# A change to a kernel

A Trainium2 kernel in Tile for eight cores. Each change is traced through the code before it is run; then its result is given, and at the end why.

## The inputs

From the reference program:

~~~python
D_MODEL = 1024
BATCH = 1
SEQ = 512
DEPTH = 1
ATTN_HEADS = 8
KV_HEADS = 2
HEAD_DIM = 64
GQA_GROUP = ATTN_HEADS // KV_HEADS
ATTN_WIDTH = ATTN_HEADS * HEAD_DIM
KV_WIDTH = KV_HEADS * HEAD_DIM
WINDOW = 128
ATTN_BLOCK = 128
ROPE_DIM = HEAD_DIM // 4
ROPE_THETA = 500000.0
RNN_WIDTH = D_MODEL // 2
RNN_HEADS = 8
RNN_HEAD_DIM = RNN_WIDTH // RNN_HEADS
CONV_WIDTH = 4
LRU_C = 8.0
MIX_WIDTH = ATTN_WIDTH + RNN_WIDTH
IN_WIDTH = ATTN_WIDTH + 2 * KV_WIDTH + 2 * RNN_WIDTH
PEER_HEADS = 8
PEER_N_KEYS = 128
PEER_N_EXPERTS = PEER_N_KEYS * PEER_N_KEYS
PEER_HALF_DIM = 128
PEER_TOPK = 16
PEER_CHUNK = 128
ALPHA = (2.0 * DEPTH) ** 0.25
BETA = (8.0 * DEPTH) ** -0.25
EPS = 1e-5
kernel_name = "hymba_hawk_swa_sink_peer_deepnorm"
_first_inputs = setup_float32
_narrow_inputs = setup_float32
~~~

The reference program's inputs, by name, type and shape, before any split over the cores:

~~~text
x: bfloat16 [1, 512, 1024]
w_in: bfloat16 [1024, 1792]
b_in: bfloat16 [1792]
attn_sinks: bfloat16 [8]
conv_w: bfloat16 [4, 512]
conv_b: bfloat16 [512]
gate_a_w: bfloat16 [8, 64, 64]
gate_a_b: bfloat16 [512]
gate_x_w: bfloat16 [8, 64, 64]
gate_x_b: bfloat16 [512]
lru_lambda: bfloat16 [512]
norm_attn_g: bfloat16 [512]
norm_rnn_g: bfloat16 [512]
w_out: bfloat16 [1024, 1024]
b_out: bfloat16 [1024]
ln1_g: bfloat16 [1024]
ln1_b: bfloat16 [1024]
peer_w_q: bfloat16 [1024, 2048]
peer_keys_1: bfloat16 [128, 128]
peer_keys_2: bfloat16 [128, 128]
peer_u: bfloat16 [16384, 1024]
peer_v: bfloat16 [16384, 1024]
ln2_g: bfloat16 [1024]
ln2_b: bfloat16 [1024]
~~~

## The kernel

This version passes the check below.

~~~python
import numpy as np
import ml_dtypes
import concourse.bass as bass
from concourse import mybir
from concourse.kernels.custom_comms.mesh import (
    tile_mesh_allgather_device,
    tile_mesh_alltoall_device,
)
AX = ("core_a", "core_b", "hbm")
GROUPS = [list(range(8))]
BF = mybir.dt.bfloat16
F32 = mybir.dt.float32
I32 = mybir.dt.int32
ACT = mybir.ActivationFunctionType
OP = mybir.AluOpType
AXL = mybir.AxisListType
ALPHA = 2.0 ** 0.25
EPS = 1e-5
NEG = -3.0e38
TC = 32
NCH = 2
CAND = [(0, 1, 16), (1, 1, 8), (2, 1, 5), (3, 1, 4), (4, 1, 3), (5, 3, 2), (8, 8, 1)]
NC_ = 50
def input_shard_spec():
    return {
        "conv_w": (None, AX),
        "conv_b": (AX,),
        "gate_a_w": (AX, None, None),
        "gate_x_w": (AX, None, None),
        "gate_a_b": (AX,),
        "gate_x_b": (AX,),
        "lru_lambda": (AX,),
        "attn_sinks": (AX,),
        "peer_u": (AX, None),
        "peer_v": (AX, None),
    }
def _consts():
    cb = np.zeros((128, 928), np.float32)
    cb[:, 0:128] = np.eye(128)
    q = np.arange(128)[:, None]
    k = np.arange(256)[None, :]
    diff = 128 + q - k
    cb[:, 128:384] = np.where((diff >= 0) & (diff < 128), 0.0, -1e30)
    cb[:, 672:928] = np.repeat(127 - np.arange(128), 2)[None, :]
    pp = np.arange(128)
    for b in (0, 64):
        for i in range(8):
            cb[b + i + 8, 384 + b + i] = 1.0
            cb[b + i, 384 + b + i + 8] = 1.0
    cb[:, 512:544] = pp[:, None] % 16 == np.arange(32)[None, :] // 2
    hi = np.float32(np.float32(ALPHA).astype(ml_dtypes.bfloat16))
    cb[0:64, 544:608] = np.eye(64) * hi
    cb[0:64, 608:672] = np.eye(64) * (ALPHA - hi)
    pos = np.arange(512, dtype=np.float32)
    inv = np.float32(500000.0) ** (-np.arange(0, 16, 2, dtype=np.float32) / np.float32(16))
    ang = (pos[:, None] * inv[None, :]).astype(np.float32)
    cos, sin = np.cos(ang).T, np.sin(ang).T
    cf = np.zeros((128, 1280), np.float32)
    cf[:, 0:512] = 1.0
    for b in (0, 64):
        cf[b:b + 8, 0:512] = cos
        cf[b + 8:b + 16, 0:512] = cos
        cf[b:b + 8, 512:1024] = -sin
        cf[b + 8:b + 16, 512:1024] = sin
    cf[:, 1024:1152] = 0.5 * (pp[:, None] % 64 == pp[None, :] % 64)
    cf[:, 1152:1280] = 0.25 * (pp[:, None] % 32 == pp[None, :] % 32)
    ci = np.tile((127 - np.arange(128)).astype(np.int32)[None, :], (128, 1))
    return cb.astype(ml_dtypes.bfloat16), cf, ci
def kernel(tc, ins, outs):
    nc = tc.nc
    out = outs[0]
    cb_np, cf_np, ci_np = _consts()
    cb_d = nc.inline_tensor(cb_np, "const_b")
    cf_d = nc.inline_tensor(cf_np, "const_f")
    ci_d = nc.inline_tensor(ci_np, "const_i")
    with tc.sbuf_pool(name="p", bufs=1) as P, tc.psum_pool(name="ps", bufs=8) as PS, \
            tc.sbuf_pool(name="x", bufs=1) as X, \
            tc.sbuf_pool(name="w", bufs=2) as WK, tc.tile_pool(name="d", bufs=1, space=bass.MemoryType.DRAM) as DR:
        bump = [0]
        def XF(shape, dtype, name):
            n = int(np.prod(shape[1:])) * (2 if dtype == BF else 4)
            o = bump[0]
            bump[0] = o + (n + 31) // 32 * 32
            assert bump[0] <= 65536, bump
            return X.tile(shape, dtype, name=name, offset=o)
        def XO(shape, dtype, name, kb):
            return X.tile(shape, dtype, name=name, offset=kb * 1024)
        def ps(shape, dtype=F32):
            return PS.tile(shape, dtype, name="b", tag="b")
        H = slice(64, 128)
        L = slice(0, 64)
        msched = tc.manual_schedule()
        msched.__enter__()
        wz = P.tile([128, 512], BF, name="wz")
        nc.vector.memset(wz[:], 0.0)
        ones = P.tile([1, 512], BF, name="ones")
        vec = P.tile([128, 8], BF, name="vec")
        cw = P.tile([64, 4], BF, name="cw")
        gw = P.tile([128, 2, 64], BF, name="gw")
        sink = P.tile([128, 1], BF, name="sink")
        vrow = P.tile([24, 128], BF, name="vrow")
        idt = P.tile([128, 128], BF, name="idt")
        ident = idt[:]
        x_sb = XF([128, 4, 1024], BF, "x_sb")
        wB = XF([128, 8, 2, 64], BF, "wB")
        wA = XF([128, 8, 3, 64], BF, "wA")
        xT = XF([128, 8, 512], BF, "xT")
        cf = XF([128, 1024], F32, "cf")
        t1 = XF([128, 512], BF, "t1")
        t2 = XF([128, 512], BF, "t2")
        brow = XF([1, 64], BF, "brow")
        assert bump[0] <= 32768, bump
        bump[0] = 32768
        nc.vector.memset(ones[:], 1.0)
        nc.vector.memset(cf[:, 0:512], 1.0)
        nc.vector.memset(cf[:, 512:1024], 0.0)
        negs = P.tile([128, 2 * NC_], F32, name="negs")
        nc.vector.memset(negs[:], NEG)
        blk = P.tile([128, 128], BF, name="blk")
        nc.vector.memset(blk[:], 0.0)
        nc.vector.memset(blk[0:64, 0:64], 1.0)
        nc.vector.memset(blk[H, 64:128], 1.0)
        onesS = P.tile([128, 128], BF, name="onesS")
        nc.vector.memset(onesS[:], 1.0 / 1024)
        epsc = P.tile([128, 1], F32, name="epsc")
        nc.vector.memset(epsc[:], EPS)
        def vload(q, i, nme):
            q.dma_start(out=vec[H, i:i + 1], in_=ins[nme].rearrange("(p o) -> p o", o=1), allow_slow_non_contiguous=True)
        xv = ins["x"].rearrange("b (n p) d -> p (b n) d", p=128)
        win = ins["w_in"].rearrange("(n p) c -> p n c", p=128)
        bin2 = ins["b_in"].rearrange("(o c) -> o c", o=1)
        nc.sync.dma_start(out=x_sb[:, 0, :], in_=xv[:, 0, :])
        nc.sync.dma_start(out=x_sb[:, 1, :], in_=xv[:, 1, :])
        pid = nc.sync.partition_id()
        kvg = nc.s_assert_within(pid >> 2, 0, 1)
        gpid = nc.gpsimd.partition_id()
        gkvg = nc.s_assert_within(gpid >> 2, 0, 1)
        vload(nc.scalar, 3, "lru_lambda")
        nc.scalar.dma_start(out=idt[:], in_=cb_d[:, 0:128])
        nc.scalar.dma_start(out=x_sb[:, 2, :], in_=xv[:, 2, :])
        nc.scalar.dma_start(out=x_sb[:, 3, :], in_=xv[:, 3, :])
        cb = P.tile([128, 544], BF, name="cb")
        maskc = cb[:, 0:256]
        perm = cb[:, 256:384]
        sel = cb[:, 384:416]
        alphaI = [cb[0:64, 416 + 64 * i:480 + 64 * i] for i in range(2)]
        for t, g, c in ((wB, 0, pid * 64 + 768), (wB, 1, pid * 64 + 1280), (wA, 0, pid * 64),
                        (wA, 1, kvg * 64 + 512), (wA, 2, kvg * 64 + 640)):
            nc.sync.dma_start(out=t[:, :, g, :], in_=win[:, :, bass.ds(c, 64)])
            if t is wA and g == 1:
                nc.sync.dma_start(out=cb[:], in_=cb_d[:, 128:672])
        bcol = P.tile([128, 2], BF, name="bcol")
        binc = ins["b_in"].rearrange("(p o) -> p o", o=1)
        for ps_, i, c in ((slice(0, 64), 0, gpid * 64 + 768), (H, 0, gpid * 64 + 1280), (slice(0, 64), 1, gpid * 64),
                          (H, 1, gkvg * 64 + 512)):
            nc.gpsimd.dma_start(out=bcol[ps_, i:i + 1], in_=binc[bass.ds(c, 64), :], allow_slow_non_contiguous=True)
            if i == 0 and ps_ is H:
                nc.gpsimd.dma_start(out=cw[:], in_=ins["conv_w"].rearrange("j c -> c j"), allow_slow_non_contiguous=True)
        for b in (0, 64):
            nc.gpsimd.dma_start(out=cf[b:b + 16, :], in_=cf_d[b:b + 16, 0:1024])
        nc.gpsimd.dma_start(out=brow[:], in_=bin2[:, bass.ds(gkvg * 64 + 640, 64)])
        nc.gpsimd.dma_start(out=sink[:], in_=ins["attn_sinks"].rearrange("(o c) -> o c", o=1).broadcast_to([128, 1]))
        for i, nme in enumerate(("conv_b", "gate_a_b", "gate_x_b")):
            vload(nc.sync, i, nme)
        nc.sync.dma_start(out=gw[H, 0, :], in_=ins["gate_a_w"].rearrange("o i j -> (o i) j"))
        nc.sync.dma_start(out=gw[H, 1, :], in_=ins["gate_x_w"].rearrange("o i j -> (o i) j"))
        wo = XO([128, 8, 1024], BF, "wo", 64)
        wov = ins["w_out"].rearrange("(h r p) d -> h p r d", h=2, p=64)
        nc.sync.dma_start(out=wo[0:64], in_=wov[0])
        nc.sync.dma_start(out=wo[H], in_=wov[1])
        nc.sync.dma_start(out=vrow[0:8, 0:64], in_=ins["norm_attn_g"].rearrange("(r p) -> r p", p=64))
        nc.sync.dma_start(out=vrow[0:8, 64:128], in_=ins["norm_rnn_g"].rearrange("(r p) -> r p", p=64))
        nc.sync.dma_start(out=vrow[8:16, :], in_=ins["ln1_g"].rearrange("(r p) -> r p", p=128))
        nc.sync.dma_start(out=vrow[16:24, :], in_=ins["ln1_b"].rearrange("(r p) -> r p", p=128))
        x_own = P.tile([64, 1024], BF, name="x_own")
        bro = P.tile([1, 1024], BF, name="bro")
        xo = ins["x"].rearrange("b t d -> (b t) d")
        nc.sync.dma_start(out=x_own[:], in_=xo[bass.ds(pid * 64, 64), :])
        nc.sync.dma_start(out=bro[:], in_=ins["b_out"].rearrange("(o c) -> o c", o=1))
        kn = P.tile([128, 2, 128], BF, name="kn")
        pairs = P.tile([128, 128], F32, name="pairs")
        pair4 = pairs[:]
        ci = P.tile([128, 128], I32, name="ci")
        wqv = ins["peer_w_q"].rearrange("(n p) c -> p n c", p=128)
        wqs = [XO([128, 2, 2048], BF, f"wq{i}", o) for i, o in enumerate((80, 88, 32, 40))]
        uv = ins["peer_u"].rearrange("(j p) d -> p j d", p=128)
        vv = ins["peer_v"].rearrange("(j p) d -> p j d", p=128)
        us = [XO([128, 4, 1024], BF, f"u{i}", o) for i, o in enumerate((96, 104, 0, 8))]
        vs = [XO([128, 4, 1024], BF, f"v{i}", 32 + 8 * i) for i in range(4)]
        uT = P.tile([128, 8, 2048], BF, name="uT")
        def uload(i, q=nc.sync):
            q.dma_start(out=us[i][:], in_=uv[:, 4 * i:4 * i + 4, :])
        def wqload(i, a=0, b=2, q=nc.sync):
            q.dma_start(out=wqs[i][:, a:b, :], in_=wqv[:, 2 * i + a:2 * i + b, :])
        uload(0)
        nc.sync.dma_start(out=us[1][:, 0:2], in_=uv[:, 4:6, :])
        lam = P.tile([128, 10], F32, name="lam")
        nc.scalar.activation(lam[H, 0:1], vec[H, 3:4], ACT.Abs)
        nc.scalar.activation(lam[H, 1:2], lam[H, 0:1], ACT.Exp, scale=-1.0)
        nc.scalar.activation(lam[H, 2:3], lam[H, 1:2], ACT.Ln, bias=1.0)
        nc.scalar.activation(lam[H, 8:9], lam[H, 2:3], ACT.Gelu_apprx_tanh)
        wps = ps([128, 512])
        for i in range(7):
            nc.tensor.matmul(wps[:], wz[:, 0:128], wz[:], start=True, stop=True)
        for n in range(4):
            t = ps([128, 8, 128], BF)
            for k in range(8):
                nc.tensor.transpose(t[:, k, :], x_sb[:, n, k * 128:(k + 1) * 128], ident)
            if n == 3:
                nc.vector.tensor_copy(xT[:, 0:4, n * 128:(n + 1) * 128], t[:, 0:4, :])
                nc.scalar.copy(xT[:, 4:8, n * 128:(n + 1) * 128], t[:, 4:8, :])
            else:
                nc.vector.tensor_copy(xT[:, :, n * 128:(n + 1) * 128], t[:])
        cdiag = XF([64, 4, 64], BF, "cdiag")
        for j in range(4):
            nc.gpsimd.tensor_tensor(cdiag[:, j, :], ident[0:64, 0:64], cw[:, j:j + 1].broadcast_to([64, 64]), OP.mult)
        cst = P.tile([128, 8], F32, name="cst")
        nc.gpsimd.tensor_copy(cst[H, 0:1], vec[H, 0:1])
        nc.gpsimd.tensor_scalar(cst[H, 1:3], vec[H, 1:3], 0.5, None, OP.mult)
        nc.gpsimd.tensor_scalar(lam[H, 3:4], vec[H, 3:4], -1.0, 0.0, OP.mult, OP.max)
        nc.gpsimd.tensor_tensor(lam[H, 4:5], lam[H, 2:3], lam[H, 3:4], OP.add)
        nc.gpsimd.tensor_scalar(cst[H, 3:4], lam[H, 4:5], 4.0, None, OP.mult)
        nc.gpsimd.tensor_scalar(cst[H, 4:5], lam[H, 4:5], -4.0, None, OP.mult)
        nc.gpsimd.tensor_copy(cst[L, 0:5], cst[H, 0:5])
        nc.gpsimd.tensor_copy(gw[L, :, :], gw[H, :, :])
        sinkf = P.tile([128, 1], F32, name="sinkf")
        nc.gpsimd.tensor_copy(sinkf[:], sink[:])
        def zpass(w):
            t = ps([128, 512])
            for k in range(8):
                nc.tensor.matmul(t[:], w(k), xT[:, k, :], start=(k == 0), stop=(k == 7))
            return t
        bcf = P.tile([128, 2], F32, name="bcf")
        nc.vector.tensor_copy(bcf[:], bcol[:])
        zB = zpass(lambda k: wB[:, k].rearrange("p g c -> p (g c)"))
        xpad = XF([64, 515], BF, "xpad")
        nc.vector.memset(xpad[:, 0:3], 0.0)
        nc.scalar.activation(xpad[:, 3:515], zB[0:64, :], ACT.Identity, bias=bcf[0:64, 0:1])
        gel = XF([128, 256], F32, "gel")
        halves = ((H, slice(0, 256)), (L, slice(256, 512)))
        for p_, c_ in halves:
            nc.scalar.activation(gel[p_, :], zB[H, c_], ACT.Gelu_apprx_tanh, bias=bcf[H, 0:1])
        nc.scalar.activation(lam[H, 9:10], lam[H, 0:1], ACT.Exp, scale=-1.0)
        zA = zpass(lambda k: wA[:, k, 0:2].rearrange("p g c -> p (g c)"))
        qraw = XF([128, 512], BF, "qraw")
        nc.vector.tensor_scalar(qraw[:], zA[:], bcf[:, 1:2], None, OP.add)
        nc.vector.scalar_tensor_tensor(t1[:], zA[:], bcf[:, 1:2], cf[:, 0:512], OP.add, OP.mult)
        psc = ps([128, 256])
        for p_, c_ in halves:
            for j in range(4):
                nc.tensor.matmul(psc[p_, :], cdiag[:, j, :], xpad[:, c_.start + j:c_.stop + j], start=(j == 0), stop=(j == 3))
        zR = ps([128, 512])
        nc.tensor.matmul(zR[:], perm, qraw[:], start=True, stop=True)
        xcb = XF([128, 256], BF, "xcb")
        nc.scalar.activation(xcb[:], psc[:], ACT.Identity, bias=cst[:, 0:1])
        xc = XF([128, 256], F32, "xc")
        nc.scalar.activation(xc[:], psc[:], ACT.Identity, bias=cst[:, 0:1])
        psv = ps([128, 4, 64])
        def vproj(n):
            for k in range(8):
                nc.tensor.matmul(psv[:, n, :], xT[:, k, n * 128:(n + 1) * 128], wA[:, k, 2, :], start=(k == 0), stop=False)
            nc.tensor.matmul(psv[:, n, :], ones[:, 0:128], brow[:], start=False, stop=True)
        vproj(0)
        psg = ps([128, 2, 256])
        for g in range(2):
            for p_, _ in halves:
                nc.tensor.matmul(psg[p_, g, :], gw[p_, g, :], xcb[p_, :], start=True, stop=True)
        qk = XF([128, 512], BF, "qk")
        kT = XF([64, 512], BF, "kT")
        nc.vector.tensor_tensor(t2[:], zR[:], cf[:, 512:1024], OP.mult)
        nc.vector.tensor_add(qk[:], t1[:], t2[:])
        nc.vector.tensor_copy(kT[:], qk[H, :])
        mixT = P.tile([128, 512], BF, name="mixT")
        th = XF([128, 2, 256], F32, "th")
        for g in range(2):
            nc.scalar.activation(th[:, g, :], psg[:, g, :], ACT.Tanh, bias=cst[:, 1 + g:2 + g], scale=0.5)
        ix = XF([128, 256], F32, "ix")
        vtok = XF([128, 4, 64], BF, "vtok")
        vproj(1)
        psS = [ps([128, 2, 256]) for _ in range(2)]
        for i in range(2):
            nc.tensor.matmul(psS[i][:], ident, maskc.unsqueeze(1).broadcast_to([128, 2, 256]), start=True, stop=False)
        for n in range(4):
            o = psS[n // 2][:, n % 2, :]
            q = qk[0:64, n * 128:(n + 1) * 128]
            if n == 0:
                nc.tensor.matmul(o[:, 128:256], q, kT[:, 0:128], start=False, stop=False)
            else:
                nc.tensor.matmul(o, q, kT[:, (n - 1) * 128:(n + 1) * 128], start=False, stop=(n % 2 == 1))
        for n in range(2, 4):
            vproj(n)
        vcol = P.tile([128, 24], F32, name="vcol")
        av = XF([128, 256], F32, "av")
        nc.scalar.activation(av[:], th[:, 0, :], ACT.Exp, bias=cst[:, 4:5], scale=cst[:, 4:5])
        ty = XF([128, 256], F32, "ty")
        nc.scalar.activation(ty[:], th[:, 0, :], ACT.Tanh, bias=cst[:, 3:4], scale=cst[:, 3:4])
        nc.scalar.copy(vtok[:], psv[:])
        a2 = XF([128, 256], F32, "a2")
        nc.gpsimd.tensor_tensor(a2[:], av[:], av[:], OP.mult)
        nc.gpsimd.tensor_tensor(ix[:], th[:, 1, :], xc[:], OP.mult)
        nc.gpsimd.tensor_tensor(ix[:], ix[:], xc[:], OP.add)
        mx = P.tile([128, 4], F32, name="mx")
        m = P.tile([128, 4], F32, name="m")
        negm = P.tile([128, 4], F32, name="negm")
        pr = XF([128, 4, 256], BF, "pr")
        den = P.tile([128, 4], F32, name="den")
        es = P.tile([128, 4], F32, name="es")
        rden = P.tile([128, 4], F32, name="rden")
        for g in range(2):
            a = slice(2 * g, 2 * g + 2)
            if g == 0:
                nc.vector.tensor_reduce(mx[:, 0:1], psS[0][:, 0, 128:256], AXL.X, OP.max)
                nc.vector.tensor_reduce(mx[:, 1:2], psS[0][:, 1, :], AXL.X, OP.max)
            else:
                nc.vector.tensor_reduce(mx[:, 2:4], psS[1][:], AXL.X, OP.max)
            nc.vector.tensor_scalar(m[:, a], mx[:, a], 0.125, sinkf[:], OP.mult, OP.max)
            nc.vector.tensor_scalar(negm[:, a], m[:, a], -1.0, None, OP.mult)
        for g in range(2):
            a = slice(2 * g, 2 * g + 2)
            for n in (2 * g, 2 * g + 1):
                lo = 128 if n == 0 else 0
                nc.scalar.activation(pr[:, n, lo:256], psS[g][:, n % 2, lo:256], ACT.Exp, bias=negm[:, n:n + 1], scale=0.125,
                                     accum_out=den[:, n:n + 1])
            nc.scalar.activation(es[:, a], negm[:, a], ACT.Exp, bias=sinkf[:])
        sq = XF([128, 256], F32, "sq")
        cp = XF([64, 256], F32, "cp")
        pT = ps([128, 7, 128], BF)
        pTs = XF([128, 7, 128], BF, "pTs")
        def warm(n):
            t = ps([128, 512])
            for i in range(n):
                nc.tensor.matmul(t[:], wz[:, 0:128], wz[:], start=True, stop=True)
        warm(3)
        for g in range(2):
            a = slice(2 * g, 2 * g + 2)
            nc.vector.tensor_add(den[:, a], den[:, a], es[:, a])
            nc.vector.reciprocal(rden[:, a], den[:, a])
            for n in (2 * g, 2 * g + 1):
                lo = 128 if n == 0 else 0
                nc.vector.tensor_scalar(pr[:, n, lo:256], pr[:, n, lo:256], rden[:, n:n + 1], None, OP.mult)
                for s in range(2):
                    if n == 0 and s == 0:
                        continue
                    nc.tensor.transpose(pT[:, 2 * n + s - 1, :], pr[:, n, s * 128:(s + 1) * 128], ident)
            if g == 0:
                nc.vector.scalar_tensor_tensor(a2[:], a2[:], 1.0, ty[:], OP.add, OP.mult)
                nc.scalar.activation(sq[:], a2[:], ACT.Sqrt, scale=0.25)
                nc.vector.tensor_tensor_scan(cp[:], av[L, :], wz[L, 0:256], 1.0, OP.mult, OP.add)
                nc.gpsimd.tensor_tensor(cp[:], cp[:], gel[L, :], OP.mult)
        warm(2)
        nc.vector.tensor_copy(pTs[:, 0:3], pT[:, 0:3])
        nc.vector.tensor_copy(pTs[:, 3:7], pT[:, 3:7])
        nc.vector.tensor_mul(ix[:], ix[:], sq[:])
        hr = XF([128, 256], F32, "hr")
        nc.vector.tensor_tensor_scan(hr[:], av[:], ix[:], 0.0, OP.mult, OP.add)
        hl = P.tile([64, 1], F32, name="hl")
        nc.vector.tensor_copy(hl[:], hr[H, 255:256])
        nc.vector.tensor_mul(hr[:], hr[:], gel[:])
        psO = ps([64, 512])
        for n in range(4):
            o = psO[:, n * 128:(n + 1) * 128]
            if n > 0:
                nc.tensor.matmul(o, vtok[:, n - 1, :], pTs[:, 2 * n - 1, :], start=True, stop=False)
            nc.tensor.matmul(o, vtok[:, n, :], pTs[:, 2 * n, :], start=(n == 0), stop=True)
        nc.scalar.copy(mixT[0:64, :], psO[:])
        nc.vector.scalar_tensor_tensor(mixT[H, 256:512], cp[:], hl[:], hr[L, :], OP.mult, OP.add)
        nc.scalar.copy(mixT[H, 0:256], hr[H, :])
        kyT = P.tile([128, 2, 128], BF, name="kyT")
        def utrans_pe(j):
            t = ps([128, 8, 128], BF)
            for k in range(8):
                nc.tensor.transpose(t[:, k, :], us[j // 4][:, j % 4, k * 128:(k + 1) * 128], ident)
            return t
        def utrans_ev(j, t, eng=None):
            (nc.scalar.copy if (j % 2 if eng is None else eng) else nc.vector.tensor_copy)(uT[:, :, j * 128:(j + 1) * 128], t[:])
        def utrans(j, eng=None):
            utrans_ev(j, utrans_pe(j), eng)
        utrans(0, 0)
        hpa = [ps([128, 4, 64]) for _ in range(2)]
        for k in range(8):
            for i in range(2):
                nc.tensor.matmul(hpa[k // 4][:, k % 4, :], x_own[:, 128 * k:128 * k + 128], alphaI[i], start=(k % 4 == 0 and i == 0), stop=False)
            nc.tensor.matmul(hpa[k // 4][:, k % 4, :], bro[:, 128 * k:128 * k + 128], ones[:, 0:64], start=False, stop=False)
        vps = ps([128, 24], BF)
        nc.tensor.transpose(vps[:], vrow[:], ident[0:24, 0:24])
        nc.vector.tensor_copy(vcol[:], vps[:])
        mixR = P.tile([128, 8, 64], BF, name="mixR")
        tile_mesh_alltoall_device(tc, mixR[:], mixT[:].rearrange("p (s f) -> p s f", s=8), replica_groups=GROUPS)
        gate = P.tile([1, 2, 64], BF, name="gate")
        nc.gpsimd.dma_start(out=us[1][:, 2:4], in_=uv[:, 6:8, :])
        wqload(0, 0, 2, nc.gpsimd)
        for i in range(2):
            nc.gpsimd.dma_start(out=kn[:, i, :], in_=ins[f"peer_keys_{i + 1}"][:, :])
        for i in range(1, 3):
            wqload(i, 0, 2, nc.gpsimd)
        sqx = P.tile([128, 8, 64], BF, name="sqx")
        nc.vector.tensor_mul(sqx[:], mixR[:], mixR[:])
        mixG = P.tile([128, 8, 64], BF, name="mixG")
        nc.vector.tensor_tensor(mixG[:], mixR[:], vcol[:, 0:8].unsqueeze(2).broadcast_to([128, 8, 64]), OP.mult)
        pss = ps([128, 64])
        for r in range(8):
            nc.tensor.matmul(pss[:], blk[:], sqx[:, r, :], start=(r == 0), stop=(r == 7))
        rs = P.tile([128, 2, 64], F32, name="rs")
        nc.scalar.activation(rs[:, 0, :], pss[:], ACT.Sqrt, bias=epsc[:], scale=1.0 / 512)
        ut = [utrans_pe(1), utrans_pe(2)]
        utrans_ev(1, ut[0], 1)
        nc.vector.reciprocal(rs[:, 1, :], rs[:, 0, :])
        mixS = P.tile([128, 8, 64], BF, name="mixS")
        for g in range(2):
            b = slice(4 * g, 4 * g + 4)
            nc.vector.tensor_tensor(mixS[:, b], mixG[:, b], rs[:, 1, :].unsqueeze(1).broadcast_to([128, 4, 64]), OP.mult)
        utrans_ev(2, ut[1], 0)
        hsq = P.tile([128, 8, 2, 64], BF, name="hsq")
        for rh in range(2):
            for a in range(2):
                for r in range(4 * rh, 4 * rh + 4):
                    for k in range(4 * a, 4 * a + 4):
                        nc.tensor.matmul(hpa[a][:, k % 4, :], wo[:, r, 128 * k:128 * k + 128], mixS[:, r, :], start=False,
                                         stop=(r == 7 and k % 4 == 3))
        nc.scalar.activation(hsq[:, 0:4, 1, :], hpa[0][:], ACT.Square)
        nc.vector.tensor_copy(hsq[:, 4:8, 0, :], hpa[1][:])
        nc.vector.tensor_copy(hsq[:, 0:4, 0, :], hpa[0][:])
        nc.scalar.activation(hsq[:, 4:8, 1, :], hpa[1][:], ACT.Square)
        tk = ps([128, 2, 128], BF)
        for q in range(2):
            nc.tensor.transpose(tk[:, q, :], kn[:, q, :], ident)
        ut = [utrans_pe(3)]
        pst = ps([128, 2, 64])
        for k in range(8):
            nc.tensor.matmul(pst[:], onesS[:], hsq[:, k], start=(k == 0), stop=(k == 7))
        mn = P.tile([128, 4, 64], F32, name="mn")
        hc = P.tile([128, 8, 64], F32, name="hc")
        nc.vector.tensor_copy(mn[:, 3, :], pst[:, 0, :])
        nc.vector.tensor_tensor(mn[:, 0, :], mn[:, 3, :], mn[:, 3, :], OP.mult)
        nc.vector.tensor_tensor(mn[:, 1, :], pst[:, 1, :], mn[:, 0, :], OP.subtract)
        nc.scalar.activation(mn[:, 2, :], mn[:, 1, :], ACT.Sqrt, bias=epsc[:])
        for a in range(2):
            nc.vector.tensor_tensor(hc[:, 4 * a:4 * a + 4], hpa[a][:], mn[:, 3, :].unsqueeze(1).broadcast_to([128, 4, 64]), OP.subtract)
        nc.vector.reciprocal(mn[:, 2, :], mn[:, 2, :])
        xhb = P.tile([128, 8, 64], BF, name="xhb")
        for a in range(2):
            nc.vector.tensor_tensor(xhb[:, 4 * a:4 * a + 4], hc[:, 4 * a:4 * a + 4],
                                    mn[:, 2, :].unsqueeze(1).broadcast_to([128, 4, 64]), OP.mult)
        ut += [utrans_pe(j) for j in range(4, 7)]
        wps = ps([128, 512])
        for i in range(6):
            nc.tensor.matmul(wps[:], wz[:, 0:128], wz[:], start=True, stop=True)
        h1o = P.tile([128, 8, 64], BF, name="h1o")
        for k in range(8):
            if k in (0, 1, 2):
                nc.scalar.activation(h1o[:, k, :], xhb[:, k, :], ACT.Identity, bias=vcol[:, 16 + k:17 + k], scale=vcol[:, 8 + k:9 + k])
            else:
                nc.vector.tensor_scalar(h1o[:, k, :], xhb[:, k, :], vcol[:, 8 + k:9 + k], vcol[:, 16 + k:17 + k], OP.mult, OP.add)
        for j in range(3, 7):
            utrans_ev(j, ut[j - 3])
        nc.scalar.copy(kyT[:], tk[:])
        def rstd(ln, pair, mv):
            pm = ps([128, 2])
            nc.tensor.matmul(pm[:], pair, mv[:], start=True, stop=True)
            nc.vector.tensor_copy(ln[:, 0:2], pm[:])
            nc.vector.scalar_tensor_tensor(ln[:, 2:3], ln[:, 0:1], ln[:, 0:1], ln[:, 1:2], OP.mult, OP.subtract)
            nc.scalar.activation(ln[:, 2:3], ln[:, 2:3], ACT.Sqrt, bias=epsc[:], scale=-1.0)
        hall = P.tile([128, 8, 512], BF, name="hall")
        tile_mesh_allgather_device(tc, hall[:], h1o[:].rearrange("p k t -> p (k t)"), "R p f -> S p R f", replica_groups=GROUPS)
        wqload(3, 0, 2, nc.gpsimd)
        nc.gpsimd.dma_start(out=ci[:], in_=ci_d[:, :])
        iot = P.tile([128, 256], BF, name="iot")
        iota2 = iot[:]
        nc.gpsimd.dma_start(out=iot[:], in_=cb_d[:, 672:928])
        uload(2, nc.gpsimd)
        uload(3, nc.gpsimd)
        nc.sync.dma_start(out=gate[:, 1, :], in_=hall[0:1, 0, 0:64])
        for i in range(4):
            nc.sync.dma_start(out=vs[i][:], in_=vv[:, 4 * i:4 * i + 4, :])
        pairs = P.tile([128, 128], F32, name="pairs")
        pair4 = pairs[:]
        nc.sync.dma_start(out=pairs[:], in_=cf_d[:, 1152:1280])
        rows2 = P.tile([128, 2, 256], BF, name="rows2")
        for i, nme in enumerate(("ln2_g", "ln2_b")):
            for q in range(4):
                nc.sync.dma_start(out=rows2[32 * q:32 * q + 32, i, :],
                                  in_=ins[nme].rearrange("(o c) -> o c", o=1)[:, 256 * q:256 * q + 256].broadcast_to([32, 256]))
        tt = ps([64, 8, 128], BF)
        for k in range(8):
            nc.tensor.transpose(tt[:, k, :], h1o[:, k, :], ident)
        hds = P.tile([64, 1024], F32, name="hds")
        nc.scalar.activation(hds[:], tt[:].rearrange("t k d -> t (k d)"), ACT.Copy, scale=ALPHA)
        hd = DR.tile([64, 1024], F32, name="hd")
        nc.sync.dma_start(out=hd[:], in_=hds[:])
        hA = P.tile([128, 4, 256], F32, name="hA")
        hdv = hd[:].rearrange("(c t) d -> t c d", c=4)
        for q in range(4):
            for u in range(2):
                nc.sync.dma_start(out=hA[32 * q + u:32 * q + 32:2], in_=hdv[:, :, 256 * q:256 * q + 256])
        msched.__exit__(None, None, None)
        pesched = tc.manual_schedule(engines={mybir.EngineType.PE})
        pesched.__enter__()
        qT = P.tile([128, 16, 64], BF, name="qT")
        tq = [ps([128, 8, 64]) for _ in range(2)]
        def qproj(k0, k1):
            for g in range(2):
                for b in range(8):
                    for k in range(k0, k1):
                        nc.tensor.matmul(tq[g][:, b, :], wqs[k // 2][:, k % 2, (g * 8 + b) * 128:(g * 8 + b + 1) * 128], h1o[:, k, :],
                                         start=(k == 0 and b == 0), stop=(k == 7 and b == 7))
                if k1 == 8:
                    nc.any.tensor_copy(qT[:, g * 8:(g + 1) * 8, :], tq[g][:])
        qproj(0, 4)
        qproj(4, 6)
        aT = XO([128, 16, 8, 64], BF, "aT", 64)
        hv = hall[:].rearrange("p r (k t) -> p r k t", k=8)
        def ublock(j):
            t = ps([128, 8, 64])
            for k in range(8):
                nc.tensor.matmul(t[:], uT[:, k, j * 128:(j + 1) * 128], hv[:, :, k, :], start=(k == 0), stop=(k == 7))
            nc.scalar.activation(aT[:, j], t[:], ACT.Gelu_apprx_tanh)
        ublock(0)
        qproj(6, 8)
        ublock(1)
        grs = []
        for c in range(NCH):
            sp = ps([128, 4, 128])
            for hg in range(2):
                for hq in range(4):
                    for s in range(2):
                        nc.tensor.matmul(sp[32 * hq:32 * hq + 32, hg * 2 + s, :], qT[:, (hg * 4 + hq) * 2 + s, c * TC:(c + 1) * TC],
                                         kyT[:, s, :], start=True, stop=True, tile_position=(0, 32 * hq))
            key = WK.tile([128, 4, 128], I32, name="key")
            nc.vector.scalar_tensor_tensor(key[:], sp[:].bitcast(I32), -128, ci[:].unsqueeze(1).broadcast_to([128, 4, 128]),
                                           OP.bitwise_and, OP.bitwise_or)
            keyf = key[:].bitcast(F32)
            v16 = WK.tile([128, 4, 16], F32, name="v16")
            for b in range(4):
                nc.vector.max(v16[:, b, 0:8], keyf[:, b, :])
                nc.vector.match_replace(keyf[:, b, :], v16[:, b, 0:8], keyf[:, b, :], NEG)
                nc.vector.max(v16[:, b, 8:16], keyf[:, b, :])
            v4 = v16[:].rearrange("p (g s) k -> p g s k", g=2)
            r16 = WK.tile([128, 2, 2, 16], I32, name="r16")
            v4i = v4.bitcast(I32)
            nc.vector.tensor_scalar(r16[:, :, 0, :], v4i[:, :, 0, :], 127, 7, OP.bitwise_and, OP.logical_shift_left)
            nc.vector.tensor_scalar(r16[:, :, 1, :], v4i[:, :, 1, :], 127, None, OP.bitwise_and)
            cand = WK.tile([128, 2, NC_], F32, name="cand")
            ei = WK.tile([128, 2, NC_], I32, name="ei")
            o = 0
            for i0, ni, nj in CAND:
                def view(tile, src):
                    dst = tile[:, :, o:o + ni * nj].rearrange("p g (i j) -> p g i j", i=ni)
                    a = src[:, :, 0, i0:i0 + ni].unsqueeze(3).broadcast_to([128, 2, ni, nj])
                    b_ = src[:, :, 1, 0:nj].unsqueeze(2).broadcast_to([128, 2, ni, nj])
                    return dst, a, b_
                nc.vector.tensor_tensor(*view(cand, v4), OP.add)
                nc.gpsimd.tensor_tensor(*view(ei, r16[:]), OP.add)
                o += ni * nj
            sc = WK.tile([128, 2, 16], F32, name="sc")
            cw2 = WK.tile([128, 2, NC_], F32, name="cw2")
            for g in range(2):
                nc.vector.max(sc[:, g, 0:8], cand[:, g, :])
                nc.vector.match_replace(cw2[:, g, :], sc[:, g, 0:8], cand[:, g, :], NEG)
                nc.vector.max(sc[:, g, 8:16], cw2[:, g, :])
            ck = WK.tile([128, 2, NC_], I32, name="ck")
            nc.vector.scalar_tensor_tensor(ck[:], cand[:].bitcast(I32), -16384, ei[:], OP.bitwise_and, OP.bitwise_or)
            mk = WK.tile([128, 2, NC_], I32, name="mk")
            nc.vector.tensor_tensor(mk[:], cand[:], sc[:, :, 15:16].broadcast_to([128, 2, NC_]), OP.is_lt)
            ckf = ck[:].bitcast(F32)
            nc.vector.copy_predicated(ckf, mk[:], negs[:].rearrange("p (g n) -> p g n", g=2))
            k16 = WK.tile([128, 2, 16], F32, name="k16")
            for g in range(2):
                nc.vector.max(k16[:, g, 0:8], ckf[:, g, :])
                nc.vector.match_replace(ckf[:, g, :], k16[:, g, 0:8], ckf[:, g, :], NEG)
                nc.vector.max(k16[:, g, 8:16], ckf[:, g, :])
            k16i = k16[:].rearrange("p g k -> p (g k)").bitcast(I32)
            ee = WK.tile([128, 2, 32], I32, name="ee")
            nc.vector.tensor_scalar(ee[:, 0, :], k16i, 16256, 7, OP.bitwise_and, OP.logical_shift_right)
            nc.vector.tensor_scalar(ee[:, 1, :], k16i, 127, None, OP.bitwise_and)
            pk = WK.tile([128, 3, 32], BF, name="pk")
            nc.vector.tensor_copy(pk[:, 0:2, :], ee[:])
            dx = WK.tile([128, 2, 16], F32, name="dx")
            nc.vector.tensor_tensor(dx[:], sc[:], sc[:, :, 0:1].broadcast_to([128, 2, 16]), OP.subtract)
            tg = WK.tile([128, 2, 16], F32, name="tg")
            nc.scalar.activation(tg[:], dx[:], ACT.Tanh, scale=0.5)
            dn = WK.tile([128, 2, 16], F32, name="dn")
            nc.vector.tensor_scalar(dn[:], tg[:], -1.0, 1.0, OP.mult, OP.add)
            nc.vector.reciprocal(dn[:], dn[:])
            ge = WK.tile([128, 2, 16], F32, name="ge")
            nc.vector.scalar_tensor_tensor(ge[:], tg[:], 1.0, dn[:], OP.add, OP.mult)
            sm = WK.tile([128, 2], F32, name="sm")
            nc.vector.tensor_reduce(sm[:], ge[:], AXL.X, OP.add)
            nc.vector.reciprocal(sm[:], sm[:])
            nc.vector.tensor_tensor(pk[:, 2, :].rearrange("p (g k) -> p g k", g=2), ge[:],
                                    sm[:].unsqueeze(2).broadcast_to([128, 2, 16]), OP.mult)
            kt = WK.tile([128, 3, 32], BF, name="kt")
            nc.vector.transpose(kt[:].rearrange("p a b -> p (a b)"), pk[:].rearrange("p a b -> p (a b)"))
            o1 = XO([128, 16, 128, 2], BF, "o1", 80)
            o2 = XO([128, 16, 128, 2], BF, "o2", 88)
            io = iota2.rearrange("p (e b) -> p e b", b=2).unsqueeze(1).broadcast_to([128, 16, 128, 2])
            def kb(i):
                return kt[:, i, :].rearrange("p (a b) -> p a b", b=2).unsqueeze(2).broadcast_to([128, 16, 128, 2])
            if c == 0:
                utrans(7)
            for j in range(8 * c, 8 * c + 8):
                if j > 1:
                    ublock(j)
                if 4 <= j < 8:
                    utrans(2 * j)
                    utrans(2 * j + 1)
            gs = XO([128, 128, TC], BF, f"gs{c}", 96 + 8 * c)
            for q in range(4):
                a = slice(4 * q, 4 * q + 4)
                nc.vector.tensor_tensor(o2[:, a], io[:, a], kb(1)[:, a], OP.is_equal)
                nc.vector.tensor_tensor(o1[:, a], io[:, a], kb(0)[:, a], OP.is_equal)
                nc.vector.tensor_tensor(o1[:, a], o1[:, a], kb(2)[:, a], OP.mult)
                for u in range(2):
                    pg = ps([128, 4, 128])
                    for w in range(4):
                        t_ = q * 8 + u * 4 + w
                        nc.tensor.matmul(pg[:, w, :], o2[:, t_ // 2, :, t_ % 2], o1[:, t_ // 2, :, t_ % 2], start=True, stop=True)
                    t0 = q * 8 + u * 4
                    nc.scalar.copy(gs[:, :, t0:t0 + 4].rearrange("p e t -> p t e"), pg[:])
            gr = XO([128, 8, 16, TC], BF, f"gr{c}", 8 * c)
            tile_mesh_alltoall_device(tc, gr[:].rearrange("p r j t -> p r (j t)"),
                                      gs[:].rearrange("p (s j) t -> p s (j t)", s=8), replica_groups=GROUPS)
            grs.append(gr)
        pesched.__exit__(None, None, None)
        pesched = tc.manual_schedule(engines={mybir.EngineType.PE, mybir.EngineType.DVE, mybir.EngineType.Activation})
        pesched.__enter__()
        wts, sos, ros, falls = [], [], [], []
        def wtmul(cq):
            wt = XO([128, 16, 8, 16], BF, f"wt{cq}", 16 + 4 * cq)
            sl = slice(16 * (cq % 2), 16 * (cq % 2) + 16)
            for q in range(4):
                a = slice(4 * q, 4 * q + 4)
                nc.vector.tensor_tensor(wt[:, a], aT[:, a, :, 16 * cq:16 * cq + 16],
                                        grs[cq // 2][:, :, a, sl].rearrange("p r j t -> p j r t"), OP.mult)
            wts.append(wt)
        wtmul(0)
        wtmul(1)
        for cq in range(4):
            sos.append(XO([128, 1024], BF, f"so{cq}", 80 + 2 * cq))
            ros.append(XO([128, 1024], BF, f"ro{cq}", 88 + 2 * cq))
            falls.append(XO([128, 1024], BF, f"fall{cq}", 96 + 2 * cq))
        coll = tc.collective(replica_groups=GROUPS, shared_outs=[t[:] for t in ros + falls], sems=10)
        cc = coll.__enter__()
        nsem = [0]
        def exchange(dst, src, **kw):
            recv = cc.sems[nsem[0]]
            nsem[0] += 1
            inc = cc.remote_dma_broadcast_einops(dst, src, remote_sem=recv, **kw)
            cc.wait_inc(recv, inc, acquire=[dst])
        def vpart(cq, o, w, mid=None, at=10):
            t = ps([128, w])
            for j in range(16):
                if j == at and mid:
                    mid()
                nc.tensor.matmul(t[:], wts[cq][:, j].rearrange("p r t -> p (r t)"), vs[j // 4][:, j % 4, o:o + w],
                                 start=(j == 0), stop=(j == 15))
            h = w // 2
            nc.scalar.copy(sos[cq][:, o:o + h], t[:, 0:h])
            nc.vector.tensor_copy(sos[cq][:, o + h:o + w], t[:, h:w])
        def send(cq, c):
            exchange(ros[cq][:, c], sos[cq][:, c], rearrange="R (S t) f -> S (R t) f")
        state = {}
        def reduce(cq):
            red = ps([128, 256])
            for q in range(4):
                nc.tensor.matmul(red[32 * q:32 * q + 32, :], sel, ros[cq][:, 256 * q:256 * q + 256], start=True, stop=True,
                                 tile_position=(0, 32 * q))
            y = P.tile([128, 256], F32, name=f"y{cq}")
            nc.vector.tensor_tensor(y[:], red[:], hA[:, cq, :], OP.add)
            st = P.tile([128, 6], F32, name=f"st{cq}")
            nc.vector.bn_stats(st[:], y[:])
            mv = P.tile([128, 2], F32, name=f"mv{cq}")
            nc.vector.bn_aggr(mv[:], st[:])
            nc.vector.scalar_tensor_tensor(mv[:, 1:2], mv[:, 0:1], mv[:, 0:1], mv[:, 1:2], OP.mult, OP.add)
            state[cq] = y, mv
        def norm2(cq):
            y, mv = state[cq]
            ln = P.tile([128, 4], F32, name=f"ln{cq}")
            rstd(ln, pair4, mv)
            nc.vector.scalar_tensor_tensor(y[:], y[:], ln[:, 0:1], rows2[:, 0, :], OP.subtract, OP.mult)
            nc.vector.reciprocal(ln[:, 3:4], ln[:, 2:3])
            fin = P.tile([128, 256], BF, name=f"fin{cq}")
            nc.vector.scalar_tensor_tensor(fin[:], y[:], ln[:, 3:4], rows2[:, 1, :], OP.mult, OP.add)
            fall = falls[cq]
            exchange(fall[:], fin[0::2], repeat="R (q t) f -> S (R t) (q f)", sizes={"q": 4})
            nc.sync.dma_start(out=out.rearrange("b (r c t) d -> c (b r) t d", r=8, c=4)[cq], in_=fall[:])
        for cq in range(4):
            vpart(cq, 0, 512)
            if cq == 0:
                wtmul(2)
                wtmul(3)
            if cq == 3:
                send(3, slice(0, 512))
            if cq >= 1:
                reduce(cq - 1)
            mid = (lambda: norm2(cq - 1)) if cq >= 1 else None
            if cq < 3:
                vpart(cq, 512, 512, mid)
                send(cq, slice(0, 1024))
            else:
                vpart(3, 512, 256)
                send(3, slice(512, 768))
                vpart(3, 768, 256, mid, 1)
                send(3, slice(768, 1024))
        reduce(3)
        norm2(3)
        coll.__exit__(None, None, None)
        pesched.__exit__(None, None, None)
~~~

## The check

Each version is built for the chip and then run in the instruction-level simulator with its race detector on. The run must end, and the outputs must be finite and agree with the reference within bounds. A version can fail by a data race, a semaphore race, a deadlock, NaN or inf, wrong values, a read of memory that it has not written, or a refusal by the build. The simulator fills memory that was never written with NaN and refuses most reads of bytes that still belong to an earlier tile. Tile gives a tile its slot at its first write; tiles of one tag take their slots in the order in which the code first writes them, while other ready work may be reordered; a deadlock over slots is found when the kernel is built. The race detector takes semaphore waits and drains, with what follows from them, as order. Queue order serves between TensorE's matmuls and transposes, except in the row-tile case below; on another engine it does not order a compute instruction's write after an earlier compute instruction's read, whatever the distance. It also counts as data races, when nothing orders them, two engines on one PSUM bank and 32-partition quadrant, reads included; two matmuls from different row tiles of one tiling mode into one bank and quadrant; and two Pool instructions in which different Q7 cores both read or both write the same 16 partitions, the cores being counted from each operand's start partition. A wait on an engine's compute instruction covers its earlier compute instructions. Most reads of SBUF or PSUM bytes last written under another tensor's name are refused, padding included.

## Change 1, to the kernel above

~~~diff
--- before.py
+++ after.py
@@ -276,7 +276,6 @@
             nc.scalar.activation(th[:, g, :], psg[:, g, :], ACT.Tanh, bias=cst[:, 1 + g:2 + g], scale=0.5)
         ix = XF([128, 256], F32, "ix")
         vtok = XF([128, 4, 64], BF, "vtok")
-        vproj(1)
         psS = [ps([128, 2, 256]) for _ in range(2)]
         for i in range(2):
             nc.tensor.matmul(psS[i][:], ident, maskc.unsqueeze(1).broadcast_to([128, 2, 256]), start=True, stop=False)
@@ -287,14 +286,13 @@
                 nc.tensor.matmul(o[:, 128:256], q, kT[:, 0:128], start=False, stop=False)
             else:
                 nc.tensor.matmul(o, q, kT[:, (n - 1) * 128:(n + 1) * 128], start=False, stop=(n % 2 == 1))
-        for n in range(2, 4):
+        for n in range(1, 4):
             vproj(n)
         vcol = P.tile([128, 24], F32, name="vcol")
         av = XF([128, 256], F32, "av")
         nc.scalar.activation(av[:], th[:, 0, :], ACT.Exp, bias=cst[:, 4:5], scale=cst[:, 4:5])
         ty = XF([128, 256], F32, "ty")
         nc.scalar.activation(ty[:], th[:, 0, :], ACT.Tanh, bias=cst[:, 3:4], scale=cst[:, 3:4])
-        nc.scalar.copy(vtok[:], psv[:])
         a2 = XF([128, 256], F32, "a2")
         nc.gpsimd.tensor_tensor(a2[:], av[:], av[:], OP.mult)
         nc.gpsimd.tensor_tensor(ix[:], th[:, 1, :], xc[:], OP.mult)
@@ -315,13 +313,12 @@
                 nc.vector.tensor_reduce(mx[:, 2:4], psS[1][:], AXL.X, OP.max)
             nc.vector.tensor_scalar(m[:, a], mx[:, a], 0.125, sinkf[:], OP.mult, OP.max)
             nc.vector.tensor_scalar(negm[:, a], m[:, a], -1.0, None, OP.mult)
-        for g in range(2):
-            a = slice(2 * g, 2 * g + 2)
-            for n in (2 * g, 2 * g + 1):
-                lo = 128 if n == 0 else 0
-                nc.scalar.activation(pr[:, n, lo:256], psS[g][:, n % 2, lo:256], ACT.Exp, bias=negm[:, n:n + 1], scale=0.125,
-                                     accum_out=den[:, n:n + 1])
-            nc.scalar.activation(es[:, a], negm[:, a], ACT.Exp, bias=sinkf[:])
+        for n in range(4):
+            if n == 2:
+                nc.scalar.activation(es[:], negm[:], ACT.Exp, bias=sinkf[:])
+            lo = 128 if n == 0 else 0
+            nc.scalar.activation(pr[:, n, lo:256], psS[n // 2][:, n % 2, lo:256], ACT.Exp, bias=negm[:, n:n + 1], scale=0.125,
+                                 accum_out=den[:, n:n + 1])
         sq = XF([128, 256], F32, "sq")
         cp = XF([64, 256], F32, "cp")
         pT = ps([128, 7, 128], BF)
@@ -330,6 +327,11 @@
             t = ps([128, 512])
             for i in range(n):
                 nc.tensor.matmul(t[:], wz[:, 0:128], wz[:], start=True, stop=True)
+        nc.vector.scalar_tensor_tensor(a2[:], a2[:], 1.0, ty[:], OP.add, OP.mult)
+        nc.scalar.activation(sq[:], a2[:], ACT.Sqrt, scale=0.25)
+        nc.scalar.copy(vtok[:], psv[:])
+        nc.gpsimd.tensor_tensor_scan(cp[:], av[L, :], wz[L, 0:256], 1.0, OP.mult, OP.add)
+        nc.gpsimd.tensor_tensor(cp[:], cp[:], gel[L, :], OP.mult)
         warm(3)
         for g in range(2):
             a = slice(2 * g, 2 * g + 2)
@@ -342,11 +344,6 @@
                     if n == 0 and s == 0:
                         continue
                     nc.tensor.transpose(pT[:, 2 * n + s - 1, :], pr[:, n, s * 128:(s + 1) * 128], ident)
-            if g == 0:
-                nc.vector.scalar_tensor_tensor(a2[:], a2[:], 1.0, ty[:], OP.add, OP.mult)
-                nc.scalar.activation(sq[:], a2[:], ACT.Sqrt, scale=0.25)
-                nc.vector.tensor_tensor_scan(cp[:], av[L, :], wz[L, 0:256], 1.0, OP.mult, OP.add)
-                nc.gpsimd.tensor_tensor(cp[:], cp[:], gel[L, :], OP.mult)
         warm(2)
         nc.vector.tensor_copy(pTs[:, 0:3], pT[:, 0:3])
         nc.vector.tensor_copy(pTs[:, 3:7], pT[:, 3:7])
@@ -375,15 +372,14 @@
             (nc.scalar.copy if (j % 2 if eng is None else eng) else nc.vector.tensor_copy)(uT[:, :, j * 128:(j + 1) * 128], t[:])
         def utrans(j, eng=None):
             utrans_ev(j, utrans_pe(j), eng)
+        vps = ps([128, 24], BF)
+        nc.tensor.transpose(vps[:], vrow[:], ident[0:24, 0:24])
         utrans(0, 0)
         hpa = [ps([128, 4, 64]) for _ in range(2)]
         for k in range(8):
             for i in range(2):
                 nc.tensor.matmul(hpa[k // 4][:, k % 4, :], x_own[:, 128 * k:128 * k + 128], alphaI[i], start=(k % 4 == 0 and i == 0), stop=False)
             nc.tensor.matmul(hpa[k // 4][:, k % 4, :], bro[:, 128 * k:128 * k + 128], ones[:, 0:64], start=False, stop=False)
-        vps = ps([128, 24], BF)
-        nc.tensor.transpose(vps[:], vrow[:], ident[0:24, 0:24])
-        nc.vector.tensor_copy(vcol[:], vps[:])
         mixR = P.tile([128, 8, 64], BF, name="mixR")
         tile_mesh_alltoall_device(tc, mixR[:], mixT[:].rearrange("p (s f) -> p s f", s=8), replica_groups=GROUPS)
         gate = P.tile([1, 2, 64], BF, name="gate")
@@ -395,6 +391,7 @@
             wqload(i, 0, 2, nc.gpsimd)
         sqx = P.tile([128, 8, 64], BF, name="sqx")
         nc.vector.tensor_mul(sqx[:], mixR[:], mixR[:])
+        nc.vector.tensor_copy(vcol[:], vps[:])
         mixG = P.tile([128, 8, 64], BF, name="mixG")
         nc.vector.tensor_tensor(mixG[:], mixR[:], vcol[:, 0:8].unsqueeze(2).broadcast_to([128, 8, 64]), OP.mult)
         pss = ps([128, 64])
~~~

### Trace

1. The hunks in order.
 - Hunks 1 and 2: `vproj(1)` moves from before the `psS` mask matmuls to after the score matmuls, as `for n in range(1, 4)`. It touches `psv` only. `nc.scalar.copy(vtok[:], psv[:])` is removed here.
 - Hunk 3: the Exp loop is flattened to `n` in 0..3. `es` becomes one [128,4] activation at `n == 2`.
 - Hunk 4: before `warm(3)` come the `a2` update on VectorE, the Sqrt into `sq`, the `vtok` copy, the `cp` scan (now on `nc.gpsimd`) and the `cp` product on Pool.
 - Hunk 5: those instructions, the `vtok` copy apart, leave the `g == 0` branch.
 - Hunks 6 and 7: the `vps` tile and its transpose move before `utrans(0, 0)`. Its copy into `vcol` moves after `tensor_mul(sqx...)`.

2. `psv` is [128,4,64] fp32, 1 KiB in one bank. Does a later `start` spoil an earlier group? `vproj(0)` ends with `stop=True` on columns 0-63. `vproj(1)` opens with `start=(k == 0)` on columns 64-127. By the Trainium skill's PSUM page, that clears the written bits of the bank and leaves its data. No group returns to its columns after finishing: n=0, then 1, 2, 3 each run nine matmuls to completion. The score matmuls between them write `psS[0]` and `psS[1]`, which have their own banks as live tiles. The values of `psv` are unchanged.

3. `vtok` is now written after Sqrt. Who reads it, and in which order? The readers are the `psO` matmuls with `vtok[:, n - 1, :]` and `vtok[:, n, :]`, traced after `warm(2)`. The write is traced before `warm(3)`, so the dependency is read-after-write and gets its semaphore. `psv` now stays live through the exponentials.

4. Scalar order is now `av`, `ty`, Exp n=0, Exp n=1, `es`, Exp n=2, Exp n=3, Sqrt, `vtok` copy. At n=2, `es[:]` reads all four columns of `negm`. VectorE writes columns 0-1 at g=0 and 2-3 at g=1, both traced earlier. `es` is fully written, and `den[:, a] + es[:, a]` takes it after. For n=0, `lo` is 128 and the bank is `psS[0]`; n=1 also reads `psS[0]`, and n=2 and n=3 read `psS[1]`. Indices equal the old `n % 2` and `g`. Each accumulator column is separate.

5. Can the earlier Sqrt form a cycle? It waits on VectorE's `a2` update. That waits on Pool's `a2` square and on Scalar's `ty`. VectorE has just before it the reductions, `m` and `negm`, which need `psS` from TensorE and `sinkf` from Pool. The later VectorE `den` additions wait on Scalar's Exps and `es`, issued ahead of Sqrt. Every edge points backward in the traced order. `sq` is read later by `tensor_mul(ix[:], ix[:], sq[:])`, with the write already traced.

6. The scan on Pool: `nc.gpsimd.tensor_tensor_scan(cp[:], av[L, :], wz[L, 0:256], 1.0, OP.mult, OP.add)`. Memory: `av` fp32 [64,256], `wz` bf16 [64,256], `cp` fp32 [64,256], all SBUF, so the ban on Pool in PSUM is not met. The recurrence runs along the free dimension, each partition separately, so cores need no data of one another. `wz` was zeroed by memset and `av` written by Scalar's Exp. Does Pool accept the opcode? The Trainium skill does not say: its GPSIMD page names common operations without giving a full list. This is the one unproved point.

7. Pool neighbours. Before the scan stand the two `ix` instructions over 128 partitions. The scan's operands start at partition 0, 64 partitions, so cores 0-3 serve partitions 0-63 in both. The product after it reads `cp[:]` and `gel[L, :]`, also from 0. Core k owns the same 16 partitions in each, so no two cores meet on one block. The in-place `cp` dependency is on one tile and Tile orders it. VectorE's final reader, `scalar_tensor_tensor(mixT[H, 256:512], cp[:], hl[:], hr[L, :], ...)`, is traced later and waits on the product.

8. Does moving the scan disturb memory? `cp` and `sq` keep their `XF` calls and offsets, with no new tile. `wq2` and `wq3` overlay 32-48 KiB, but their loads are traced after the all-to-all, later than all these accesses, so the release waits cover the moved readers.

9. `vps`: eight PSUM slots under tag `b`. First writes now run `psO`, `vps`, `utrans(0)`, `hpa[0]`, `hpa[1]`, `pss`, `ut[0]`, `ut[1]`. When `pss` arrives, `vps` and the two `hpa` tiles are the long-lived ones, then `pss`, `ut[0]` and `ut[1]`: six of eight. `vps` is freed by `tensor_copy(vcol[:], vps[:])`, which waits on nothing after itself. VectorE reaches it after `sqx`, which waits on `mixR` from the exchange. The exchange needs `mixT`, made earlier from `psO`, `hr` and `cp`. No slot is demanded by a producer of `mixR` behind `vps`, so no cycle closes.

10. `vps` contents: four DMAs fill rows 0-8, 8-16 and 16-24 of `vrow` in full, issued well before. The bf16 transpose has 24 columns, an even unit-step run that starts on a word. `vcol` is first read by `mixG`, the very next VectorE instruction, then by `h1o`; both follow the copy in trace. Nothing reads `vcol` between the old and new places.

11. Engine meetings in PSUM: the `vps` bank is written by TensorE and read once by VectorE after a wait. `psv` is read by Scalar only after all groups. No two engines touch a bank without a traced dependency.

12. The riskiest new access is the Pool scan. Its operands are in SBUF on native partitions, written earlier, and its consumer is ordered by the `cp` dependency; only opcode acceptance stays unproved, leaving a build refusal as the chief alternative. The remaining moves keep values and order. The forecast is a pass.

Verdict before the run: it passes the check (chance of passing: 75 in 100).

### Result

The version was refused by the build.

~~~text
ValueError: I-426: Engine Pool is invalid for TensorScalarPtr instruction. Must be DVE. A tensor_tensor_scan runs only on the Vector engine (DVE), and the compiler refuses the program. Use nc.vector.tensor_tensor_scan
~~~

## Trying a fix

Steps 6 and 12 of the trace named this fault, a build refusal of the scan's opcode on Pool, as unproved. The message settles it: I-426 says Engine Pool is invalid, and that tensor_tensor_scan must run on DVE. The only such line is `nc.gpsimd.tensor_tensor_scan(cp[:], ...)`; it goes back to `nc.vector`, in its new place.

~~~diff
--- before.py
+++ after.py
@@ -331,5 +331,5 @@
         nc.scalar.activation(sq[:], a2[:], ACT.Sqrt, scale=0.25)
         nc.scalar.copy(vtok[:], psv[:])
-        nc.gpsimd.tensor_tensor_scan(cp[:], av[L, :], wz[L, 0:256], 1.0, OP.mult, OP.add)
+        nc.vector.tensor_tensor_scan(cp[:], av[L, :], wz[L, 0:256], 1.0, OP.mult, OP.add)
         nc.gpsimd.tensor_tensor(cp[:], cp[:], gel[L, :], OP.mult)
         warm(3)
~~~

The scan runs on VectorE again, as in the passing kernel, with the same operands, all starting at partition 0. Pool's product after it waits for `cp` across engines, as before. No tile or offset changes. What remains is a second fault that the refusal hid, in the moved `vps` transpose, the `vtok` copy or the merged `es`; `vps` adds one live PSUM tile among eight slots, and its order closes no cycle. A pass is likely. Chance of passing: 87 in 100.

The patched version passed the check.

The run confirms that the prefix alone caused the refusal, and that the other moves of change 1 pass together; none was tested alone, and the patched version was not run on a chip. The patch cures the fault. It gives up one part of the change, the scan on Pool, so VectorE again carries it, now ahead of the `den` additions. The product on `cp` stays on Pool.

## Why change 1 failed

The rule comes from the message: the build ties a `tensor_tensor_scan` to the Vector engine, and the prefix in the code fixes the engine. The message names only the engine and the instruction, no shape, address or order of events, and the refusal comes before any simulation. Before the change the same scan into `cp` stood under `nc.vector` inside `if g == 0`; that prefix protected it, as it still protects the scan into `hr`.

On a chip. The build refuses this version, so no program exists and nothing reaches a chip.

The trace in hindsight. Step 6 asked "Does Pool accept the opcode?" and left it open; step 12 then forecast a pass while naming a build refusal as the chief alternative. Operands in SBUF and a recurrence within each partition show that the data could be reached, not that the opcode exists on Pool. The printed code offered a warning: both scans of the passing kernel, into `cp` and `hr`, are issued on `nc.vector`, although the `cp` result goes straight to a Pool product. These are hints; the exact rule is in the message.

Step 8 names `wq2` and `wq3` as the overlay at 32 to 48 KiB; `v0` and `v1` lie there too, loaded later still. It also names too little: summing the `XF` sizes puts `cp` wholly above 48 KiB, under `v2`, and `sq` across that line, under `wq3`, `v1` and `v2`. The load of `v2` is traced after the all-gather, so the order still holds, and the patched version passed with these overlays unchanged.

To carry over. When a change moves an instruction to another engine by its prefix, check that the opcode exists on that engine, apart from where its operands lie; a `tensor_tensor_scan` must stay on `nc.vector`.
